# A change to a kernel

A Trainium2 kernel in raw Bass. Each change is traced through the code before it is run; then its result is given, and at the end why.

## The inputs

From the reference program:

~~~python
D_MODEL = 1024
BATCH = 1
SEQ = 512
DEPTH = 1
CHUNK = 64
Q_BLOCK = 128
DA_HEADS = 4
DA_HEAD_DIM = 64
DA_WIDTH = DA_HEADS * 2 * DA_HEAD_DIM
SB_HEADS = 8
SB_HEAD_DIM = 64
SB_WIDTH = SB_HEADS * SB_HEAD_DIM
MIX_WIDTH = DA_WIDTH + SB_WIDTH
IN_WIDTH = 3 * DA_WIDTH + 3 * SB_WIDTH
REL_BUCKETS = 32
REL_MAX_DIST = 128
N_GROUPS = 4
EXPERTS_PER_GROUP = 8
N_EXPERTS = N_GROUPS * EXPERTS_PER_GROUP
TOP_K = 2
EXPERT_HIDDEN = 512
MOE_BLOCK = 256
EPS = 1e-6
CTX_LEN = 256
GRID_W = 64
FOURIER_GROUPS = 4
FOURIER_GROUP_DIM = 128
FOURIER_WIDTH = FOURIER_GROUPS * FOURIER_GROUP_DIM
MLA_HEADS = 8
QK_NOPE_DIM = 64
QK_ROPE_DIM = 32
V_HEAD_DIM = 64
Q_LORA_RANK = 256
KV_LORA_RANK = 128
MIX_WIDTH_2 = FOURIER_WIDTH + MLA_HEADS * V_HEAD_DIM
KV_COL = FOURIER_WIDTH + Q_LORA_RANK
IN_WIDTH_2 = FOURIER_WIDTH + Q_LORA_RANK + KV_LORA_RANK + QK_ROPE_DIM
D_FF = -(-8 * D_MODEL // (3 * 256)) * 256
ROPE_BASE = 10000.0
NORM_EPS = 1e-6
_drawn_inputs = setup_inputs
def setup_inputs(seed=0):
    out = dict(first_inputs(seed))
    for name, value in second_inputs(seed + 1).items():
        if name != "x":
            out[name + "_2"] = value
    return out
def setup_inputs(seed=0):
    import zlib
    import numpy as np
    out = dict(_drawn_inputs(seed))
    spreads = {}
    factors = {'qn_g': 2.677,
     'kn_g': 3.153,
     'lam_q1': 62.068,
     'sb_out_g': 2.824,
     'b_router_g': 53.608,
     'b_router_e': 6.544,
     'ctx_2': 3.155,
     'g_q_a_2': 8.0,
     'g_kv_a_2': 2.978,
     'lam_k2': 2.77,
     'subln_g': 4.071,
     'g_ffn': 2.86,
     'b_ada_2': 3.83,
     'g_post_mix_2': 4.877,
     'g_pre_ffn_2': 3.261,
     'g_post_ffn_2': 4.54}
    for name, (base, spread) in spreads.items():
        noise = np.random.default_rng([zlib.crc32(name.encode()), seed]).standard_normal(out[name].shape)
        drawn = base * np.exp(spread * noise) if base else spread * noise
        out[name] = __import__('jax').numpy.asarray(drawn.astype(out[name].dtype))
    for name, factor in factors.items():
        out[name] = (out[name] * factor).astype(out[name].dtype)
    return out
~~~

## The kernel

This version passes the check below. Parts that the changes do not touch are left out, as marked.

~~~python
from contextlib import ExitStack
import numpy as np
import concourse.bass as bass
from concourse import mybir
F32 = mybir.dt.float32
F32R = mybir.dt.float32r
SBUF_BYTES = 229376
I32 = mybir.dt.int32
ALU = mybir.AluOpType
ACT = mybir.ActivationFunctionType
AX = mybir.AxisListType.X
EPS = 1e-6
# ... lines 13 to 39 left out
def mm(e, o, l, r, first, last):
    return e.matmul(o, l, r, start=first, stop=last, skip_group_check=True)
# ... lines 42 to 53 left out
def body(nc, ctx, I, out):
# ... lines 55 to 60 left out
    def again(name, shape, on, at=0):
# ... lines 62 to 66 left out
    B1 = sb("B1", [128, 4096])
    B23 = sb("B23", [128, 12288])
    B2, B3 = B23[:, 0:4096], B23[:, 4096:12288]
    TO = sb("TO", [128, 4096])
    TMP = sb("TMP", [128, 4096])
    CST = sb("CST", [128, C_END])
# ... lines 73 to 77 left out
    ps = ctx.enter_context(nc.psum_tensor("ps", [128, 8, 512], F32))
    psf = ps[:, :, :].rearrange("p b n -> p (b n)")
    P = [ps[:, b, :] for b in range(8)]
# ... lines 81 to 84 left out
    ident = CST[:, C_ID:C_ID + 128]
    blk = CST[:, C_BLK:C_BLK + 128]
    ones = CST[:, C_ONE:C_ONE + 128]
    ntri = CST[:, C_NTRI:C_NTRI + 128]
    none = CST[:, C_NONE:C_NONE + 128]
    stri = CST[:, C_STRI:C_STRI + 128]
    rev = CST[:, C_REV:C_REV + 128]
    iota = CST[:, C_IOTA:C_IOTA + 128]
    iexp = CST[:, C_IE:C_IE + 32]
    thr, thh = CST[:, C_THR:C_THR + 7], CST[:, C_THH:C_THH + 7]
    i99 = CST[:, C_I99:C_I99 + 8]
    perm = CST[:, C_PERM:C_PERM + 128]
    tok = CST[:, C_TOK:C_TOK + 4]
    fold, fold_t = (CST[:, C_FOLD + 32 * k:C_FOLD + 32 * k + 32] for k in range(2))
    at = [0]
# ... lines 100 to 103 left out
    g_attn, g_ffn, g_pre, g_pref, g_post, g_postf = (prm(8) for _ in range(6))
    qg, kg, sbg, slg, kvg = (prm(1) for _ in range(5))
# ... lines 106 to 121 left out
    mx, nm, zz, rz = (prm(6) for _ in range(4))
    S = prm(8).rearrange("p (j t) -> p j t", j=2)
# ... lines 124 to 126 left out
    xn = B1[:, :].rearrange("p (t n) -> p t n", t=4)
    junk, JX = TMP[:, 0:1024], TMP[:, 1024:2048]
    OHB = TMP[0:32, 3072:3712]
    brs = B3[0:4, 6144:6784]
    HH, HL = (again(n, [128, 8, 512], o) for n, o in (("HH", "B23"), ("HL", "TO")))
    dq, dk, sq, sk = (B3[:, 2048 * m:2048 * m + 2048].rearrange("p (m n) -> p m n", m=4) for m in range(4))
    dv = B1[:, 0:2048].rearrange("p (t n) -> p t n", t=4)
    sv = B1[:, 2048:4096].rearrange("p (t n) -> p t n", t=4)
    INIT = B1[0:64, 0:2 * NCOL].rearrange("p (n w) -> p n w", w=2)
# ... lines 136 to 139 left out
    TB = TO[:, 0:2048].rearrange("p (h n) -> p h n", h=4)
    SSQ = B2[:, 3584:4096]
    OD = TO[:, 2048:4096].rearrange("p (t n) -> p t n", t=4)
    CS = MISC[:, 0:256].rearrange("p (k r) -> p k r", r=32)
    lj, jk = MISC[:, 256:320], MISC[:, 320:448]
    ce = small[:, 0:16].rearrange("p (k r) -> p k r", r=2)
    AD = [TMP[:, 2048 + 512 * g:2560 + 512 * g] for g in range(2)] + [B2[:, 2048 + 512 * g:2560 + 512 * g] for g in range(2)]
    Z0 = small[:, 32:48]
    E = [[TMP[:, 1024 * k + 512 * j:1024 * k + 512 * j + 512] for j in range(2)] for k in range(3)]
    WT = [TMP[:, 3072 + 512 * k:3584 + 512 * k] for k in range(2)]
    DA = [(qt, h) for qt in (3, 2, 1, 0) for h in range(4)]
    oT = B3[:, 4096:6144].rearrange("p (m n) -> p m n", m=4)
    LP = [TMP[:, 1280 * k:1280 * k + 1280] for k in range(2)]
    AE = [TMP[:, 2560:3840], ring[:, 4, 2560:3840], ring[:, 0, 0:1280]]
    LH = [again(f"LH{k}", [128, 1280], "ring", SLOT * 4 + 1280 * k) for k in range(2)]
    LL = [again(f"LL{k}", [128, 1280], "TMP", 1280 * k) for k in range(2)]
    TRI = again("TRI", [128, 256], "TMP", 3840)
    ntr, nor = TRI[:, 0:128], TRI[:, 128:256]
    off = [0, 512, 896, 1152]
    grp = [(0, 512), (512, 896), (896, 1280)]
    split = [(0, 512), (512, 896), (896, 1152)]
    blocks = [[0], [1], [2, 3]]
    odv = TO[:, 2048:4096].rearrange("p (g n) -> p g n", n=128)
    OHD, OLD = again("OHD", [128, 4, 512], "B23"), again("OLD", [128, 4, 512], "B1", 2048)
    OHS, OLS = again("OHS", [128, 4, 512], "B23", 4096 + 6144), again("OLS", [128, 4, 512], "B23", 4096 + 4096)
    WO = [(0, 2), (0, 3), (0, 0), (0, 1), (1, 0), (1, 1), (1, 2), (1, 3)]
    WO_BANKS = [[0, 1, 2, 3], [6, 7, 4, 5]]
    h2T = B3[:, 0:4096].rearrange("p (c n) -> p c n", c=8)
    LT = TMP[:, 3584:4096]
    OH = [B2[:, 512 * k:512 * k + 512].rearrange("p (t n) -> p t n", t=4) for k in range(2)]
    OHX = B2[:, 1024:1536].rearrange("p (t n) -> p t n", t=4)
    XT = [B2[:, 1536 + 1024 * k:2560 + 1024 * k].rearrange("p (c n) -> p c n", c=8) for k in range(2)]
    SL = TMP[0:64, 0:512]
    HG = [TMP[0:64, 512 + 512 * k:1024 + 512 * k] for k in range(2)]
    HT = [TMP[:, 1536 + 256 * k:1792 + 256 * k].rearrange("p (f n) -> p f n", f=4) for k in range(2)]
    YH, YL = again("YH", [128, 1024], "TMP", 2048), again("YL", [128, 1024], "TMP", 3072)
    XG = B2[:, 0:1024]
    OHT = [again(f"OHT{k}", [128, 512], "B23", 1024 + 2560 * k) for k in range(2)]
    TAB = MISC[:, 0:2 * NCOL].rearrange("p (n w) -> p n w", w=2)
    PAIR = MISC[:, 112:112 + NE].rearrange("p (n w) -> p n w", w=2)
    SRC = MISC[:, 96:112].rearrange("p (t j w) -> p t j w", t=4, j=2)
    gate = SRC[:, :, :, 1].rearrange("p t j -> p j t")
    IDX = SMI[:, 12:28]
    place_of = LW[:, 0:512]
    hcT = TO[:, 0:2048].rearrange("p (c n) -> p c n", c=8)
    crows = TO[:, 2048:4096].rearrange("p (t n) -> p t n", t=2)
    SI = SMI[:, 0:8].rearrange("p (j t) -> p j t", j=2)
    itf = small[:, 56:57]
    ss_b, eps_b = small[:, 61:62], small[:, 62:63]
    dat = [0]
    def tmp(*shape):
        n = int(np.prod(shape))
# ... lines 192 to 203 left out
    WX = [B3[:, 0:4096], B2, ring[:, 3, :]]
# ... lines 205 to 216 left out
    hT = B1[:, :].rearrange("p (c n) -> p c n", c=8)
    DR = [B2[:, 128 * k:128 * k + 128] for k in range(4)]
    FT = B3[:, 0:1281]
    FCOS, FSIN = [FT[:, 257 * k:257 * k + 257] for k in range(2)], [FT[:, 514 + 255 * k:769 + 255 * k] for k in range(2)]
    FMID = FT[0:1, 1024:1281]
    CW, SW = B3[:, 2048:2560], B3[:, 2560:3072]
    Vv = B3[:, 4352:7424].rearrange("p (t n) -> p t n", t=6)
    KV = B3[:, 7424:7936]
    catT = B2.rearrange("p (c n) -> p c n", c=8)
    HTH, HTL = again("HTH", [128, 8, 512], "ring", SLOT * 2), again("HTL", [128, 8, 512], "B1")
# ... lines 227 to 248 left out
    AM = [B3[0:1, 1408:1536], B3[0:1, 1536:1664]]
    PT = [B[:, 0:3072].rearrange("p (k n) -> p k n", k=6) for B in (B1, B3)]
# ... lines 251 to 254 left out
    WH = [again(f"WH{k}", [128, 2048], o, 0) for k, o in enumerate(("B1", "TO"))]
    WL = [again(f"WL{k}", [128, 2048], o, 2048) for k, o in enumerate(("B1", "TO"))]
    xn3 = B3[:, 4096:8192].rearrange("p (t n) -> p t n", t=4)
# ... lines 258 to 272 left out
    I_WO = len(items)
    items += [I["w_o"][h] for h in range(2)]
    I_EXP = len(items)
    use = []
# ... lines 277 to 281 left out
    item_of = {u: I_EXP + n for n, u in enumerate(use)}
# ... lines 283 to 305 left out
    FIRST_SLOTS, LAST_SLOTS, LEAVE_TO = [NSLOT + 3, 1, 2, 0, 4, NSLOT + 2, NSLOT + 1, 3, NSLOT], {i1: NSLOT + 3, i1 + 1: 1, i1 + 2: 2, iw: 0, i0: 1}, I_EXP + 61
    where, before, landed = [], [], []
# ... lines 308 to 310 left out
    for i in range(len(items)):
        if i < I_EXP:
            line_up = [early[i]]
        if i == I_EXP:
            line_up = FIRST_SLOTS
        if I_EXP + 9 <= i < iw:
# ... lines 317 to 328 left out
        before.append(max([j for j in range(i) if where[j] == k], default=None))
# ... lines 330 to 333 left out
    def slot_at(i, lo, hi):
        k = where[i]
        return ring[:, k, lo:hi] if k < NSLOT else (B3[:, 0:4096], B3[:, 4096:8192], TO, MORE)[k - NSLOT][:, lo:hi]
    def slot(i, n, cols, at=0):
# ... lines 338 to 360 left out
    da_s, da_max, da_exp, da_w, da_T, da_wt, da_o, od_out = (
        sem(n) for n in ("da_s", "da_max", "da_exp", "da_w", "da_T", "da_wt", "da_o", "od_out"))
# ... lines 363 to 365 left out
    sbn_act, sbn_mm, sbn_out, od_sq, od_rs, od_nrm, od_T, od_hi, od_lo, so_hi, so_lo = (
        sem(n) for n in ("sbn_act", "sbn_mm", "sbn_out", "od_sq", "od_rs", "od_nrm", "od_T", "od_hi", "od_lo", "so_hi", "so_lo"))
    wo_hi, wo_lo, wo_mm, x1 = (sem(n) for n in ("wo_hi", "wo_lo", "wo_mm", "x1"))
    h2_sq, h2_rs, h2_T, h2c_act, h2c_dve, h2n, lg_mm, lg_cp, lg_T, rt_step, ms_set, rank_mm, s0_set = (
        sem(n) for n in ("h2_sq", "h2_rs", "h2_T", "h2c_act", "h2c_dve", "h2n", "lg_mm", "lg_cp", "lg_T", "rt_step", "ms_set", "rank_mm", "s0_set"))
# ... lines 371 to 382 left out
    spent = x_in + [prm_in, cst_in, ohb_in, brow_out, tbr_in, zero_out, eps_set, x_rstd, x_sq, xs_act, xn_act, xn_dve, qg_set, brow_mm, brow_cp,
                    xT_mm, hT_hi, hT_lo, proj_hi, proj_lo, proj_mm, dn_act, dn_mm, dqk_out, dv_out, sq_out, sk_out, sv_out,
                    tb_set, lam_dot, lam_exp, lam_set, cs_exp, cs_set, da_s, da_max, da_exp, da_w, da_q, da_r, da_T, da_wt, da_o, od_out,
                    ada_mm, ada_row, ada_T, ada_mod, tri_set, sb_z, sb_log, sb_relu, sb_lsel, sb_split, sb_s, sb_exp,
                    sb_asel, sb_oT, sbn_act, sbn_mm, sbn_out, od_sq, od_rs, od_nrm, od_T, od_hi, od_lo, so_hi, so_lo, wo_hi, x1,
                    sb_o, wo_lo, wo_mm, h2_sq, h2_rs, h2_T, h2c_act, h2c_dve, lg_mm, lg_cp, lg_T]
    again_ = iter(spent)
    ft_in, rope_in, out_done = (next(again_) for n in ("ft_in", "rope_in", "out_done"))
    xo_act, xo_T, hT_dve, hT_act = (next(again_) for n in ("xo_act", "xo_T", "hT_dve", "hT_act"))
    qa_mm, qa_act, qa_dve, qn_mm, kv_mm, kr_act, kvn_act, kvn_mm, kvn_dve = (
        next(again_) for n in ("qa_mm", "qa_act", "qa_dve", "qn_mm", "kv_mm", "kr_act", "kvn_act", "kvn_mm", "kvn_dve"))
    qr_mm, q_dve, q_act, kr_mm, kr_dve, pos_mm, pos_act, pos_dve, tu_mm, tu_dve = (
        next(again_) for n in ("qr_mm", "q_dve", "q_act", "kr_mm", "kr_dve", "pos_mm", "pos_act", "pos_dve", "tu_mm", "tu_dve"))
    v_mm, v_act, k_mm, k_dve, k_act, kr_pool = (next(again_) for n in ("v_mm", "v_act", "k_mm", "k_dve", "k_act", "kr_pool"))
    gr_out, gm_in, gf_in, cw_mm, cw_cp, fi_mm, fi_cp, eo_set, fc_mm, fc_cp, ft_mm, ft_cp, fo_cp = (
        next(again_) for n in ("gr_out", "gm_in", "gf_in", "cw_mm", "cw_cp", "fi_mm", "fi_cp", "eo_set", "fc_mm", "fc_cp", "ft_mm", "ft_cp", "fo_cp"))
    ml_s, ml_max, ml_e, ml_n, ml_T, ml_pt, ml_o, ml_cat = (
        next(again_) for n in ("ml_s", "ml_max", "ml_e", "ml_n", "ml_T", "ml_pt", "ml_o", "ml_cat"))
    wout_mm, gm_act, gm_dve, x3_act, x3n = (next(again_) for n in ("wout_mm", "gm_act", "gm_dve", "x3_act", "x3n"))
    h3_T, h3_act, h3_dve, h3_hi, h3_lo = (next(again_) for n in ("h3_T", "h3_act", "h3_dve", "h3_hi", "h3_lo"))
    w1_hi, w1_lo, w0_hi, w0_lo, ht0_hi, ht_hi, ht_lo = (
        next(again_) for n in ("w1_hi", "w1_lo", "w0_hi", "w0_lo", "ht0_hi", "ht_hi", "ht_lo"))
    wo2_hi, wo2_lo, ct_hi, ct_lo = (next(again_) for n in ("wo2_hi", "wo2_lo", "ct_hi", "ct_lo"))
    gu_last, last_mm, gf_u = (sem(n) for n in ("gu_last", "last_mm", "gf_u"))
    ws_hi, ws_lo, gu_mm, sg_act, at_dve, as_hi, as_lo, down_mm, gf_act, gf_dve = (
        next(again_) for n in ("ws_hi", "ws_lo", "gu_mm", "sg_act", "at_dve", "as_hi", "as_lo", "ffn_down_mm", "gf_act", "gf_dve"))
    def consumed(j):
        if j in ada_of:
            return ada_mm, ada_of[j] + 1
        if j < I_WO:
            return proj_lo, 4 * I_PROJ.index(j) + 4
        if j < I_EXP:
            return wo_lo, 4 * (j - I_WO) + 4
        if j < I_OUT and j in (i1, iw, i0):
            return (kv_mm, 3) if j == i1 else (k_mm, 4) if j == iw else (fi_mm, 4)
        if j < I_OUT:
            x, part = use[j - I_EXP]
            return (up_half, up_mm, dn_half, dn_mm2)[part], x // 2 + 1 if part >= 2 else x + 1
        if j < I_GU:
            return wout_mm, 6 + 2 * (j - I_OUT)
        if j < I_DN:
            return ws_lo, 2 * (j - I_GU) + 2
        return ws_lo, 22 + 2 * (j - I_DN) + 2
    def passes(step):
        def go(e):
            n = e.alloc_register("passes")
            e.reg_load(n, SMI[0:1, 8:9])
            with e.If_ne(n, 0):
                with e.Fori(0, e.snap(n, min_val=1, max_val=NOVF)):
                    step(e)
        return go
    def sp_pass(e):
        for s in (go_dve, go_pe, go_act):
            e.sem_inc(s, 1)
        e.wait_ge(ov_dve, 1)
        x = e.value_load(icell[:, 0:1], min_val=0, max_val=NE - 1)
        for h, w_in in enumerate((ov_wa, ov_wb)):
# ... lines 440 to 444 left out
    def sync(e):
        def load(i):
            n = items[i].shape[1:]
            to = slot_at(i, 0, n[0]) if len(n) == 1 else slot_at(i, 0, 4096).rearrange("p (r n) -> p r n", r=2)
            e.dma_start(to, items[i]).then_inc(slot_in[where[i]], 16)
        for t in range(4):
            e.dma_start(X[:, t, :], I["x"][0, 128 * t:128 * t + 128, :]).then_inc(x_in[t], 16)
        e.dma_start(slot_at(0, 0, 1024), items[0][:, 0:1024]).then_inc(unit0_in, 16)
        e.dma_start(PRM[:, 0:N_PARAM], I["PRM"]).then_inc(prm_in, 16)
        e.dma_start(slot_at(0, 1024, 4096), items[0][:, 1024:4096]).then_inc(slot_in[where[0]], 16)
        for i in range(1, 4):
            load(i)
        e.wait_ge(brow_cp, 2)
        e.dma_start(bdram, brs).then_inc(brow_out, 16)
        e.wait_ge(brow_out, 16)
        for i in range(4, I_ADA[8]):
            e.wait_ge(*consumed(before[i]))
            load(i)
        e.wait_ge(proj_mm, 24)
        for h in range(4):
            e.dma_start(TB[:, h, :], bass.AP(tensor=bdram.tensor, offset=640 * h, ap=[[1, 128], [1, 512]])).then_inc(tbr_in, 16)
        e.wait_ge(sb_o, 4)
        e.wait_ge(dn_mm, 8)
        load(I_ADA[8])
        load(I_ADA[9])
        for i in range(I_ADA[10], I_EXP):
            e.wait_ge(*consumed(before[i]))
            load(i)
        load(I_EXP)
        for i in range(I_EXP + 1, I_EXP + 5):
            e.wait_ge(*consumed(before[i]))
            load(i)
        e.wait_ge(wo_mm, 32)
        load(I_EXP + 5)
        load(I_EXP + 6)
        load(I_EXP + 7)
        e.wait_ge(lg_mm, 1)
        load(I_EXP + 8)
        e.wait_ge(h2n, 4)
        e.dma_start(xndram.rearrange("(t p) n -> p t n", p=128), xn).then_inc(xn_out, 16)
        for i in range(I_EXP + 9, i0):
            if i == I_EXP + 48:
                e.wait_ge(up_mm, 12)
                for s in spent:
                    e.sem_clear(s)
                e.nop().then_inc(cleared, 1)
            if i == I_EXP + 72:
                e.wait_ge(*consumed(last_in_TO))
                e.dma_start(crows, I["ctx_2"][0].rearrange("(t p) n -> p t n", p=128)).then_inc(ctx_in, 16)
            e.wait_ge(*consumed(before[i]))
            load(i)
        e.wait_ge(dn_mm2, NE // 2 - 1)
        e.wait_ge(si_set, 1)
        passes(sp_pass)(e)
        e.nop().then_inc(ov_done, 1)
        e.dma_start(FT, I["FT"]).then_inc(ft_in, 16)
        for n, g in enumerate((GPm, GPf)):
            e.dma_start(gdram[n].rearrange("(k p) -> p k", p=128), g, allow_slow_non_contiguous=True).then_inc(gr_out, 16)
        e.wait_ge(*consumed(before[i0]))
        load(i0)
        e.wait_ge(tail_mm, 16)
        e.dma_start(TMP[:, 3072:4096], I["ROPE"]).then_inc(rope_in, 16)
        e.wait_ge(*consumed(before[I_OUT]))
        load(I_OUT)
# ... lines 509 to 512 left out
        e.wait_ge(*consumed(before[I_OUT + 1]))
        load(I_OUT + 1)
        e.wait_ge(tu_dve, 10)
        e.dma_start(gpf, gdram[1:2].to_broadcast([128, 1024])).then_inc(gf_in, 16)
        for i in range(I_OUT + 2, len(items)):
            e.wait_ge(*consumed(before[i]))
            load(i)
# ... lines 520 to 560 left out
    def pe_pass(e):
# ... lines 562 to 574 left out
        e.wait_ge(ov_wa, 16)
        e.wait_ge(ov_wb, 16)
        for c in range(8):
            for j, r in enumerate((64, 0)):
                m = mm(e, P[2][r:r + 64, :], XX[:, c, :], WXU[c // 4][:, j, c % 4, :], c == 0, c == 7)
        m.then_inc(ov_pe, 1)
        e.wait_ge(ov_dve, 3)
        for f in range(4):
            m = e.transpose(P[4][:, 64 * f:64 * f + 64], HX[:, 128 * f:128 * f + 128], ident[0:64, 0:64])
        m.then_inc(ov_pe, 1)
        e.wait_ge(ov_dve, 4)
        e.wait_ge(ov_w2, 16)
        for f in range(4):
            for h in range(2):
                m = mm(e, P[6][64 * h:64 * h + 64, :], TX[:, f, :], WX2[:, h, f, :], f == 0, f == 3)
        m.then_inc(ov_pe, 1)
        e.wait_ge(ov_dve, 5)
        e.wait_ge(ov_act, 2)
        for k in range(4):
            for h in range(2):
                m = mm(e, P[2 * k + h], OGT[64 * h:64 * h + 64, 128 * k:128 * k + 128], YX[64 * h:64 * h + 64, :], True, True)
        m.then_inc(ov_pe, 1)
    def tensor(e):
        e.wait_ge(cst_in, 16)
        for k in range(4):
            if k == 2:
                e.wait_ge(xn_act, 1)
            else:
                e.wait_ge(xn_dve, (1, 2, 0, 3)[k])
            for c in range(8):
                t = e.transpose(P[c][:, 128 * k:128 * k + 128], xn[:, k, 128 * c:128 * c + 128], ident)
                if k == 3:
                    t.then_inc(xT_mm, 1)
        def ada_product(b):
            w, o = slot(I_ADA[b], 8, 512), P[7 if b < 6 else 5]
            if b:
                e.wait_ge(ada_mod, 2 * b - 1)
            else:
                e.wait_ge(cs_set, 4)
                e.wait_ge(brow_cp, 2)
            e.wait_ge(slot_in[where[I_ADA[b]]], landed[I_ADA[b]])
            for c in range(8):
                m = mm(e, o[32 * (c % 4):32 * (c % 4) + 32, :], CS[:, c, :], w[:, c, :], c < 4, c >= 4)
            m.then_inc(ada_mm, 1)
        def ada_turn(b):
            e.wait_ge(ada_row, b + 1)
            o, d = P[7 if b < 6 else 5], AD[b % 2 + 2 * (b // 6)]
# ... lines 622 to 729 left out
                               AE[x % 3][:, off[c]:off[c] + 512 - 128 * c], c == 0, c == 3)
                t.then_inc(sb_o, 1)
        def wo_norm(m):
            if m:
                e.wait_ge(sbn_act, 3 * m - 1)
            if m == 2:
                e.wait_ge(od_out, 1)
            e.wait_ge(sbn_act, 3 * m + 1)
            mm(e, P[6 + m // 2], blk, SSQ, True, True).then_inc(sbn_mm, 1)
        def turn_rows(n):
            if n:
                e.wait_ge(od_lo, n)
            else:
                e.wait_ge(ada_mod, 23)
            e.wait_ge(od_nrm, n + 1)
            qt = 3 - n
            for m in range(4):
                t = e.transpose(P[5][:, 128 * m:128 * m + 128], OD[:, qt, 128 * m:128 * m + 128], ident)
            t.then_inc(od_T, 1)
        def out_part(n, k):
            h, u = WO[n]
            hi, lo = (w[n % 2][:, :].rearrange("p (c n) -> p c n", c=2) for w in (UH, UL))
            rh, rl = (OHD, OLD) if u < 2 else (OHS, OLS)
            if n == 0 and k % 2 == 0:
                e.wait_ge(da_max, 30 + k)
            if k == 0:
                if n < 2:
                    e.wait_ge(so_lo, 2 * n + 2)
                if n == 2:
                    e.wait_ge(od_lo, 4)
                if n == 4:
                    e.wait_ge(od_out, 4)
                    e.wait_ge(da_wt, 16)
                e.wait_ge(wo_lo, n + 1)
            for c in range(2):
                q = slice(128 * k, 128 * k + 128)
                m = three(e, P[WO_BANKS[h][k]], rh[:, 2 * (u % 2) + c, q], rl[:, 2 * (u % 2) + c, q], hi[:, c, :], lo[:, c, :],
                          n % 4 == 0 and c == 0, n % 4 == 3 and c == 1)
            m.then_inc(wo_mm, 1)
        e.wait_ge(dqk_out, 8)
        e.wait_ge(sb_exp, 24)
        def da_scores(i):
            qt, h = DA[i]
            w, p = 128 * qt + 128, 2 * (i % 2)
            if i >= 2:
                e.wait_ge(da_max, 2 * (i - 2) + 2)
            for j in range(2):
                m = mm(e, P[p + j][:, 0:w], dq[64 * j:64 * j + 64, h, 128 * qt:128 * qt + 128], dk[64 * j:64 * j + 64, h, 0:w], True, True)
            m.then_inc(da_s, 1)
        for i in range(18):
            if i == 0:
                da_scores(0)
                da_scores(1)
            elif i == 1:
                da_scores(2)
            else:
                qt, h = DA[i - 2]
                b = 6 + qt % 2
                if i >= 3:
                    e.wait_ge(da_wt, i - 2)
                e.wait_ge(da_w, 2 * (i - 2) + 2)
                for c in range(qt + 1):
                    t = e.transpose(P[4][:, 128 * c:128 * c + 128], E[(i - 2) % 3][0][:, 128 * c:128 * c + 128], ident)
                t.then_inc(da_T, 1)
                if i + 1 < 16:
                    da_scores(i + 1)
                if i >= 15:
                    out_part(0, i - 15)
                if i == 2:
                    e.wait_ge(sb_oT, 4)
                if h == 0 and qt == 2:
                    e.wait_ge(sbn_act, 5)
                if h == 0 and qt < 2:
                    e.wait_ge(od_out, 2 - qt)
                if h == 0 and qt == 1:
                    e.wait_ge(sbn_act, 11)
                e.wait_ge(da_wt, i - 1)
                m = acc(e, P[b][:, 128 * h:128 * h + 128],
                        [(WT[i % 2][:, 128 * c:128 * c + 128], dv[:, c, 128 * h:128 * h + 128]) for c in range(qt + 1)])
                m.then_inc(da_o, 1)
            if i in ADA_DA:
                ada_product(ADA_DA[i])
            if i - 1 in ADA_DA:
                ada_turn(ADA_DA[i - 1])
            if i in (1, 3, 6, 8):
                wo_norm((1, 3, 6, 8).index(i))
            if i in (12, 16):
                turn_rows(i // 4 - 3)
        out_part(0, 3)
        turn_rows(2)
        out_part(1, 0)
        out_part(1, 1)
        out_part(1, 2)
        turn_rows(3)
        out_part(1, 3)
        for n in range(2, 8):
            for k in range(4):
                out_part(n, k)
        def idle_products(n):
            for _ in range(n):
                mm(e, P[3], ones, CST[:, 0:512], True, True)
        for c in range(8):
            if c == 0:
                e.wait_ge(x1, 8)
            for k in range(4):
                t = e.transpose(P[c][:, 128 * k:128 * k + 128], X[:, k, 128 * c:128 * c + 128], ident)
            t.then_inc(h2_T, 1)
        for c in range(8):
            e.wait_ge((h2c_dve, h2c_act)[c % 2], c // 2 + 1)
            m = mm(e, P[0][64 * (c % 2):64 * (c % 2) + 64, :], WR[:, c, :], h2T[:, c, :], c < 2, c >= 6)
        m.then_inc(lg_mm, 1)
        e.wait_ge(lg_cp, 1)
        for k in range(4):
            t = e.transpose(P[1][:, 128 * k:128 * k + 128], LT[:, 128 * k:128 * k + 128], ident)
        t.then_inc(lg_T, 1)
        idle_products(7)
        e.wait_ge(ms_set, 1)
        mm(e, P[2][:, 0:32], stri, MS[:, 0, :], True, True)
        mm(e, P[2][:, 32:160], ones, MS[:, 0:1, :].to_broadcast([128, 4, 32]), True, True)
        mm(e, P[2][:, 32:128], stri, MS[:, 1:4, :], False, True)
        for q in range(1, 4):
            m = mm(e, P[2][:, 32 * q + 32:160], ones, MS[:, q:q + 1, :].to_broadcast([128, 4 - q, 32]), False, True)
# ... lines 852 to 997 left out
        mm(e, P[2][:, 256:512], ones, LW[:, 0:256], True, True).then_inc(cx_mm, 1)
# ... lines 999 to 1030 left out
        mm(e, P[6], ones, QSQ[0], True, False)
        mm(e, P[6], ones, QSQ[1], False, True).then_inc(qn_mm, 1)
# ... lines 1033 to 1052 left out
        mm(e, P[6], ones, KSQ, True, True).then_inc(kvn_mm, 1)
# ... lines 1054 to 1129 left out
        def scores(i):
            h, qt, p = i // 4, i % 4, 2 * (i % 2)
            if i >= 2:
                e.wait_ge(ml_e, i - 1)
            mm(e, P[p], QB[h][:, 128 * qt:128 * qt + 128], KB[h][:, 0:512], True, True)
            mm(e, P[p + 1][:, 0:256], QB[h][:, 128 * qt:128 * qt + 128], KB[h][:, 512:768], True, True).then_inc(ml_s, 1)
# ... lines 1136 to 1265 left out
    def scalar(e):
# ... lines 1267 to 1273 left out
        e.dma_start(CST[:, :], I["CST"]).then_inc(cst_in, 16)
# ... lines 1275 to 1307 left out
        for n in range(16):
            if n == 1:
                e.wait_ge(zero_set, 2)
                e.dma_start(tdram.rearrange("(s n) w -> s (n w)", s=CAP), B1[0:64, 0:2 * NCOL]).then_inc(zero_out, 16)
# ... lines 1312 to 1339 left out
        for i in range(9):
# ... lines 1341 to 1343 left out
            if j >= 0:
                if j:
                    e.wait_ge(dn_mm, j)
                e.wait_ge(proj_mm, 17 + j)
                e.activation(NORM[0], P[6], ACT.Square).then_inc(dn_act, 1)
            if i < 8:
                logs(i, 2)
            if j >= 0:
                if j:
                    e.wait_ge(dqk_out, j)
                e.wait_ge(dn_mm, j + 1)
                ln(NORM[1], P[7], 64).then_inc(dn_act, 1)
                e.wait_ge(dn_act, 3 * j + 2)
                rsqrt(NORM[1]).then_inc(dn_act, 1)
                exps(j, 2)
            for g in (1, 0):
                if i < 8:
                    logs(i, g)
                if j >= 0:
                    exps(j, g)
            if i < 7:
                proj_high(17 + i)
        def wo_high(n):
            h, u = WO[n]
            if n % 4 == 0:
                e.wait_ge(slot_in[where[I_WO + h]], landed[I_WO + h])
            if n < 2:
                e.wait_ge(proj_mm, 24)
            else:
                e.wait_ge(wo_mm, 4 * n - 4)
            e.activation(UH[n % 2][:, :].rearrange("p (c n) -> p c n", c=2), slot(I_WO + h, 8, 512)[:, 2 * u:2 * u + 2, :],
                         ACT.Copy).then_inc(wo_hi, 1)
        def so_norm(m):
            if m:
                e.wait_ge(sbn_out, m)
            else:
                e.wait_ge(dqk_out, 8)
            e.wait_ge(sbn_mm, m + 1)
            ln(LW[:, 0:512], P[6 + m // 2], 64).then_inc(sbn_act, 1)
            e.wait_ge(sbn_act, 3 * m + 2)
            rsqrt(LW[:, 0:512]).then_inc(sbn_act, 1)
        def so_square(m):
            if m:
                e.wait_ge(sbn_mm, m)
            e.wait_ge(sb_oT, m + 1)
            e.activation(SSQ, oT[:, m, :], ACT.Square).then_inc(sbn_act, 1)
        def so_high(m):
            e.wait_ge(sbn_out, m + 1)
            e.activation(OHS[:, m, :], oT[:, m, :], ACT.Copy).then_inc(so_hi, 1)
        def od_rms(n):
            r = slice(12 - 4 * n, 16 - 4 * n)
            e.wait_ge(od_sq, 4 * n + 4)
            ln(rso[:, r], sso[:, r], 128).then_inc(od_rs, 1)
            e.wait_ge(od_rs, 2 * n + 1)
            rsqrt(rso[:, r]).then_inc(od_rs, 1)
        def od_high(n):
            qt = 3 - n
            e.wait_ge(od_T, n + 1)
            e.activation(OHD[:, :, 128 * qt:128 * qt + 128], P[5].rearrange("p (m n) -> p m n", m=4), ACT.Identity, scale=slg).then_inc(od_hi, 1)
        e.wait_ge(lam_set, 3)
        e.wait_ge(sb_o, 4)
        for i in range(18):
            y = i - 2
            if y >= 0:
                qt, h = DA[y]
                w = 128 * qt + 128
# ... lines 1410 to 1412 left out
                e.activation(WT[y % 2][:, 0:w], P[4][:, 0:w], ACT.Copy).then_inc(da_wt, 1)
            if i < 16:
                w, k = 128 * DA[i][0] + 128, i % 3
                e.wait_ge(da_max, 2 * i + 2)
                for j in range(2):
                    e.activation(E[k][j][:, 0:w], E[k][j][:, 0:w], ACT.Exp, bias=mx[:, 2 * k + j:2 * k + j + 1], scale=-1.0,
                                 accum_out=zz[:, k:k + 1] if j else Z0[:, i:i + 1]).then_inc(da_exp, 1)
            if y >= 0 and h == 3:
                e.wait_ge(da_o, y + 1)
                e.wait_ge(da_r, 4 - qt)
                for g in range(4):
                    r = slice(128 * g, 128 * g + 128)
                    a = e.activation(OD[:, qt, r], P[6 + qt % 2][:, r], ACT.Copy, scale=Z0[:, y - 3 + g:y - 2 + g])
                a.then_inc(od_out, 1)
            if i in (2, 4, 7, 9):
                so_norm((2, 4, 7, 9).index(i))
            if i in (0, 2, 4, 7):
                so_square((0, 2, 4, 7).index(i))
            if i in (4, 6, 9, 11):
                so_high((4, 6, 9, 11).index(i))
            if i in (7, 11, 15):
                od_rms(i // 4 - 1)
            if i in (13, 17):
                od_high((i - 13) // 4)
            if i in (12, 14):
                wo_high(i // 2 - 6)
        od_high(2)
        od_rms(3)
        od_high(3)
        for n in range(2, 8):
            wo_high(n)
        e.wait_ge(mod_set, 6)
        for k in range(4):
            e.wait_ge(x1, 5 + k)
            e.activation(junk, X[:, k, :], ACT.Square, accum_out=ss[:, k:k + 1]).then_inc(h2_sq, 1)
            e.wait_ge(h2_sq, k + 1)
        ln(rs, ss, 1024).then_inc(h2_rs, 1)
        e.wait_ge(h2_rs, 1)
        rsqrt(rs).then_inc(h2_rs, 1)
        for c in range(1, 8, 2):
            e.wait_ge(h2_T, c + 1)
            e.activation(h2T[:, c, :], P[c], ACT.Identity, scale=g_ffn[:, c:c + 1]).then_inc(h2c_act, 1)
        e.wait_ge(h2_rs, 2)
        for k in range(4):
            e.activation(xn[:, k, :], X[:, k, :], ACT.Identity, scale=rs[:, k:k + 1]).then_inc(h2n, 1)
        e.wait_ge(eg_sub, 1)
        e.activation(eg, eg, ACT.Exp).then_inc(eg_exp, 1)
        e.wait_ge(e2_sub, 1)
        e.activation(e2, e2, ACT.Exp).then_inc(eg_exp, 1)
        def y_high(p, h):
            e.wait_ge((dn_half, dn_mm2)[h], p + 1)
            e.activation(YH[:, 512 * h:512 * h + 512], P[6 + h], ACT.Copy, scale=PAIR[:, p, 1:2]).then_inc(yh_set, 1)
        e.wait_ge(si_set, 1)
        for x in range(NE):
            if x == 24:
                ln_exp_table()
                e.wait_ge(ctx_in, 16)
                for k in range(2):
                    e.activation(TO[:, 0:1024], crows[:, k, :], ACT.Square, accum_out=sso[:, k:k + 1]).then_inc(cr_act, 1)
                    e.wait_ge(cr_act, k + 1)
                ln(rso[:, 0:2], sso[:, 0:2], 1024).then_inc(cr_act, 1)
                e.wait_ge(cr_act, 3)
                rsqrt(rso[:, 0:2]).then_inc(cr_act, 1)
            if x:
                e.wait_ge(up_hg, x)
            e.wait_ge(up_mm, x + 1)
            e.activation(SL, P[2 + x % 2][64:128, :], ACT.Silu).then_inc(up_sl, 1)
# ... lines 1480 to 1624 left out
        for i in range(34):
# ... lines 1626 to 1641 left out
            if y >= 0:
                h, qt = y // 4, y % 4
# ... lines 1644 to 1649 left out
                e.activation(PT[h % 2][:, :, 128 * qt:128 * qt + 128], psf[:, 2048:2816].rearrange("p (c n) -> p c n", c=6),
# ... lines 1651 to 1782 left out
    def vector(e):
# ... lines 1784 to 1821 left out
        for n in range(16):
# ... lines 1823 to 1833 left out
            if n == 1:
# ... lines 1835 to 1845 left out
                e.tensor_copy(TRI[:, :], CST[:, C_NTRI:C_NTRI + 256]).then_inc(tri_set, 1)
# ... lines 1847 to 1858 left out
        for i in range(10):
            for g in (2, 1, 0):
# ... lines 1861 to 1870 left out
                if g == 2 and 1 <= i <= 8:
                    j = i - 1
                    e.wait_ge(dn_act, 3 * j + 3)
                    times((dq, dk)[j // 4][:, j % 4, :], P[6], (qg, kg)[j // 4], NORM[1], ALU.mult).then_inc(dqk_out, 1)
# ... lines 1875 to 1883 left out
        def so_low(m):
            e.wait_ge(so_hi, m + 1)
            minus(OLS[:, m, :], oT[:, m, :], OHS[:, m, :]).then_inc(so_lo, 1)
# ... lines 1887 to 1893 left out
        def od_normed(n):
            o = odv[:, 12 - 4 * n:16 - 4 * n, :]
            e.wait_ge(od_rs, 2 * n + 2)
            e.tensor_tensor(o, o, rso[:, 12 - 4 * n:16 - 4 * n].unsqueeze(2).to_broadcast([128, 4, 128]), ALU.mult).then_inc(od_nrm, 1)
        def od_low(n):
            q = slice(128 * (3 - n), 512 - 128 * n)
            e.wait_ge(od_hi, n + 1)
            times(OLD[:, :, q], P[5].rearrange("p (m n) -> p m n", m=4), slg, OHD[:, :, q], ALU.subtract).then_inc(od_lo, 1)
        def wo_low(n):
            h, u = WO[n]
            hi, lo = (x[n % 2][:, :].rearrange("p (c n) -> p c n", c=2) for x in (UH, UL))
            e.wait_ge(wo_hi, n + 1)
            minus(lo, slot(I_WO + h, 8, 512)[:, 2 * u:2 * u + 2, :], hi).then_inc(wo_lo, 1)
        e.wait_ge(tbr_in, 64)
        e.memset(TB[0:64, :, 0:64], -NEG).then_inc(tb_set, 1)
        e.wait_ge(tb_set, 1)
        for i in range(17):
            if i < 16:
                qt, h = DA[i]
                w, k, p = 128 * qt + 128, i % 3, 2 * (i % 2)
                if i >= 3:
                    e.wait_ge(da_T, i - 2)
                e.wait_ge(da_s, i + 1)
                for j in range(2):
                    e.tensor_tensor_reduce(E[k][j][:, 0:w], P[p + j][:, 0:w], TB[:, h, w - 1::-1], 1.0, 3e38,
                                           ALU.add, ALU.min, mx[:, 2 * k + j:2 * k + j + 1]).then_inc(da_max, 1)
            if i - 1 in ADA_DA:
                ada_rows(ADA_DA[i - 1])
            if i >= 1:
                y = i - 1
                w, k = 128 * DA[y][0] + 128, y % 3
                r1 = rz[:, k:k + 1]
                e.wait_ge(da_exp, 2 * y + 2)
                e.reciprocal(r1, zz[:, k:k + 1]).then_inc(da_q, 1)
                e.wait_ge(da_q, y + 1)
                times(r1, r1, nlam, Z0[:, y:y + 1], ALU.mult).then_inc(da_w, 1)
                e.wait_ge(da_w, 2 * y + 1)
                times(E[k][0][:, 0:w], E[k][1][:, 0:w], r1, E[k][0][:, 0:w], ALU.add).then_inc(da_w, 1)
                if y % 4 == 3:
                    e.reciprocal(Z0[:, y - 3:y + 1], Z0[:, y - 3:y + 1]).then_inc(da_r, 1)
            if i - 1 in ADA_DA:
                ada_cols(ADA_DA[i - 1])
            if i in (3, 5, 8, 10):
                so_gain((3, 5, 8, 10).index(i))
            if i in (5, 7, 10, 12):
                so_low((5, 7, 10, 12).index(i))
            if i == 14:
                od_low(0)
            if i in (6, 10, 14):
                od_squares((i - 6) // 4)
            if i in (8, 12, 16):
                od_normed((i - 8) // 4)
            if i in (13, 15):
                wo_low((i - 13) // 2)
        od_low(1)
        od_squares(3)
        od_low(2)
        od_normed(3)
        od_low(3)
        for n in range(2, 10):
            if n < 8:
                wo_low(n)
            if n == 2:
                e.wait_ge(ada_mod, 24)
                step = Steps(e, mod_set)
                step(e.tensor_scalar(Am, MOD[:, 8:16, :], 1.0, None, ALU.add))
                step(e.tensor_tensor(Am, Am, g_pre.unsqueeze(2).to_broadcast([128, 8, 2]), ALU.mult))
                step(e.tensor_scalar(Af, MOD[:, 32:40, 0], 1.0, None, ALU.add))
                step(e.tensor_tensor(Af, Af, g_pref, ALU.mult))
                step(e.tensor_tensor(GPm, MOD[:, 16:24, 0], g_post, ALU.mult))
                step(e.tensor_tensor(GPf, MOD[:, 40:48, 0], g_postf, ALU.mult))
            if n in (5, 9):
                h = n // 4 - 1
                for k in range(4):
                    xs = X[:, k, 512 * h:512 * h + 512]
                    e.wait_ge(wo_mm, 16 * h + 12 + k + 1)
                    e.tensor_tensor(xs, P[WO_BANKS[h][k]], xs, ALU.add).then_inc(x1, 1)
        for c in range(0, 8, 2):
            e.wait_ge(h2_T, c + 1)
            e.tensor_scalar(h2T[:, c, :], P[c], g_ffn[:, c:c + 1], None, ALU.mult).then_inc(h2c_dve, 1)
        step = Steps(e, rt_step)
        irs = tmp(4)
        e.wait_ge(h2_rs, 2)
        step(e.reciprocal(irs, rs))
        step(e.tensor_tensor(L2, mid(brt, 4), bc(irs, 36), ALU.mult))
        e.wait_ge(lg_mm, 1)
        e.tensor_copy(LT, P[0]).then_inc(lg_cp, 1)
        def tt(o, a, b, op):
            step(e.tensor_tensor(o, a, b, op))
        def red(o, a, op):
            step(e.tensor_reduce(o, a, AX, op))
        def first_max(l, n):
            top, eq, hot, ix = tmp(4), tmp(4, n), tmp(4, n), tmp(4)
            red(top, l, ALU.max)
            tt(eq, l, bc(top, n), ALU.is_equal)
            tt(eq, eq, mid(i99[:, 0:n], 4), ALU.mult)
            red(ix, eq, ALU.min)
            tt(hot, mid(i99[:, 0:n], 4), bc(ix, n), ALU.is_equal)
            return top, hot
        pl = P[1].rearrange("p (t n) -> p t n", t=4)
# ... lines 1994 to 2407 left out
def constants():
# ... lines 2409 to 2450 left out
    return {"CST": c, "OHB": ohb, "FT": ft, "ROPE": np.tile(rope, (4, 1))}
# ... lines 2452 to 2502 left out
    arrays, I = {}, {}
# ... lines 2504 to 2510 left out
        I[n] = nc.dram_tensor(f"in_{n}", a.shape, mybir.dt.from_np(a.dtype), kind="ExternalInput").ap()
# ... lines 2512 to 2515 left out
~~~

## The check

Each version is built for the chip and then run in the instruction-level simulator with its race detector on. The run must end, and the outputs must be finite and agree with the reference within bounds. A version can fail by a data race, a semaphore race, a deadlock, NaN or inf, wrong values, a read of memory that it has not written, or a refusal by the build. The simulator fills memory that was never written with NaN and refuses most reads of bytes that still belong to an earlier tile. The race detector takes semaphore waits and drains, with what follows from them, as order. Queue order serves between TensorE's matmuls and transposes, except in the row-tile case below; on another engine it does not order a compute instruction's write after an earlier compute instruction's read, whatever the distance. It also counts as data races, when nothing orders them, two engines on one PSUM bank and 32-partition quadrant, reads included; two matmuls from different row tiles of one tiling mode into one bank and quadrant; and two Pool instructions in which different Q7 cores both read or both write the same 16 partitions, the cores being counted from each operand's start partition. A wait on an engine's compute instruction covers its earlier compute instructions. Most reads of SBUF or PSUM bytes last written under another tensor's name are refused, padding included.

## Change 1, to the kernel above

~~~diff
--- before.py
+++ after.py
@@ -162,9 +162,9 @@
     odv = TO[:, 2048:4096].rearrange("p (g n) -> p g n", n=128)
     OHD, OLD = again("OHD", [128, 4, 512], "B23"), again("OLD", [128, 4, 512], "B1", 2048)
     OHS, OLS = again("OHS", [128, 4, 512], "B23", 4096 + 6144), again("OLS", [128, 4, 512], "B23", 4096 + 4096)
-    WO = [(0, 2), (0, 3), (0, 0), (0, 1), (1, 0), (1, 1), (1, 2), (1, 3)]
+    WO = [(0, 2), (0, 3), (1, 2), (1, 3), (0, 0), (0, 1), (1, 0), (1, 1)]
     WO_BANKS = [[0, 1, 2, 3], [6, 7, 4, 5]]
-    h2T = B3[:, 0:4096].rearrange("p (c n) -> p c n", c=8)
+    h2T = B1[:, :].rearrange("p (c n) -> p c n", c=8)
     LT = TMP[:, 3584:4096]
     OH = [B2[:, 512 * k:512 * k + 512].rearrange("p (t n) -> p t n", t=4) for k in range(2)]
     OHX = B2[:, 1024:1536].rearrange("p (t n) -> p t n", t=4)
@@ -412,7 +412,7 @@
         if j < I_WO:
             return proj_lo, 4 * I_PROJ.index(j) + 4
         if j < I_EXP:
-            return wo_lo, 4 * (j - I_WO) + 4
+            return wo_lo, 2 * (j - I_WO) + 6
         if j < I_OUT and j in (i1, iw, i0):
             return (kv_mm, 3) if j == i1 else (k_mm, 4) if j == iw else (fi_mm, 4)
         if j < I_OUT:
@@ -471,15 +471,20 @@
             e.wait_ge(*consumed(before[i]))
             load(i)
         load(I_EXP)
-        for i in range(I_EXP + 1, I_EXP + 5):
+        for i in (I_EXP + 1, I_EXP + 2):
+            e.wait_ge(*consumed(before[i]))
+            load(i)
+        e.wait_ge(da_max, 32)
+        load(I_EXP + 8)
+        e.wait_ge(od_T, 4)
+        load(I_EXP + 5)
+        e.wait_ge(wo_mm, 16)
+        load(I_EXP + 6)
+        for i in (I_EXP + 3, I_EXP + 4):
             e.wait_ge(*consumed(before[i]))
             load(i)
         e.wait_ge(wo_mm, 32)
-        load(I_EXP + 5)
-        load(I_EXP + 6)
         load(I_EXP + 7)
-        e.wait_ge(lg_mm, 1)
-        load(I_EXP + 8)
         e.wait_ge(h2n, 4)
         e.dma_start(xndram.rearrange("(t p) n -> p t n", p=128), xn).then_inc(xn_out, 16)
         for i in range(I_EXP + 9, i0):
@@ -750,21 +755,24 @@
             h, u = WO[n]
             hi, lo = (w[n % 2][:, :].rearrange("p (c n) -> p c n", c=2) for w in (UH, UL))
             rh, rl = (OHD, OLD) if u < 2 else (OHS, OLS)
-            if n == 0 and k % 2 == 0:
-                e.wait_ge(da_max, 30 + k)
+            if n == 0:
+                e.wait_ge(da_max, (30, 32, 16, 16)[k])
+            if n < 2 and k == 2:
+                e.wait_ge(so_lo, 2 * n + 2)
+                e.wait_ge(wo_lo, n + 1)
             if k == 0:
-                if n < 2:
-                    e.wait_ge(so_lo, 2 * n + 2)
                 if n == 2:
-                    e.wait_ge(od_lo, 4)
-                if n == 4:
                     e.wait_ge(od_out, 4)
                     e.wait_ge(da_wt, 16)
+                if n == 4:
+                    e.wait_ge(od_lo, 4)
                 e.wait_ge(wo_lo, n + 1)
+            if n == 2 and k == 3:
+                e.wait_ge(od_lo, 4)
             for c in range(2):
                 q = slice(128 * k, 128 * k + 128)
                 m = three(e, P[WO_BANKS[h][k]], rh[:, 2 * (u % 2) + c, q], rl[:, 2 * (u % 2) + c, q], hi[:, c, :], lo[:, c, :],
-                          n % 4 == 0 and c == 0, n % 4 == 3 and c == 1)
+                          u == 2 and c == 0, u == 1 and c == 1)
             m.then_inc(wo_mm, 1)
         e.wait_ge(dqk_out, 8)
         e.wait_ge(sb_exp, 24)
@@ -774,7 +782,8 @@
             if i >= 2:
                 e.wait_ge(da_max, 2 * (i - 2) + 2)
             for j in range(2):
-                m = mm(e, P[p + j][:, 0:w], dq[64 * j:64 * j + 64, h, 128 * qt:128 * qt + 128], dk[64 * j:64 * j + 64, h, 0:w], True, True)
+                o = P[p + j][:, 0:w] if i < 8 else P[i % 2][:, 256 * j:256 * j + w]
+                m = mm(e, o, dq[64 * j:64 * j + 64, h, 128 * qt:128 * qt + 128], dk[64 * j:64 * j + 64, h, 0:w], True, True)
             m.then_inc(da_s, 1)
         for i in range(18):
             if i == 0:
@@ -793,8 +802,10 @@
                 t.then_inc(da_T, 1)
                 if i + 1 < 16:
                     da_scores(i + 1)
-                if i >= 15:
-                    out_part(0, i - 15)
+                if 12 <= i < 16:
+                    out_part(i // 2 - 6, 2 + i % 2)
+                if i >= 16:
+                    out_part(0, i - 16)
                 if i == 2:
                     e.wait_ge(sb_oT, 4)
                 if h == 0 and qt == 2:
@@ -815,14 +826,14 @@
                 wo_norm((1, 3, 6, 8).index(i))
             if i in (12, 16):
                 turn_rows(i // 4 - 3)
-        out_part(0, 3)
         turn_rows(2)
         out_part(1, 0)
         out_part(1, 1)
-        out_part(1, 2)
+        for k in range(3):
+            out_part(2, k)
         turn_rows(3)
-        out_part(1, 3)
-        for n in range(2, 8):
+        out_part(2, 3)
+        for n in range(3, 8):
             for k in range(4):
                 out_part(n, k)
         def idle_products(n):
@@ -1365,12 +1376,12 @@
                 proj_high(17 + i)
         def wo_high(n):
             h, u = WO[n]
-            if n % 4 == 0:
+            if u == 2:
                 e.wait_ge(slot_in[where[I_WO + h]], landed[I_WO + h])
             if n < 2:
                 e.wait_ge(proj_mm, 24)
             else:
-                e.wait_ge(wo_mm, 4 * n - 4)
+                e.wait_ge(wo_mm, 6 if n == 2 else 4 * n - 4)
             e.activation(UH[n % 2][:, :].rearrange("p (c n) -> p c n", c=2), slot(I_WO + h, 8, 512)[:, 2 * u:2 * u + 2, :],
                          ACT.Copy).then_inc(wo_hi, 1)
         def so_norm(m):
@@ -1434,12 +1445,13 @@
                 od_rms(i // 4 - 1)
             if i in (13, 17):
                 od_high((i - 13) // 4)
-            if i in (12, 14):
-                wo_high(i // 2 - 6)
+            if i in (10, 12):
+                wo_high(i // 2 - 5)
         od_high(2)
         od_rms(3)
+        wo_high(2)
         od_high(3)
-        for n in range(2, 8):
+        for n in range(3, 8):
             wo_high(n)
         e.wait_ge(mod_set, 6)
         for k in range(4):
@@ -1453,6 +1465,7 @@
             e.wait_ge(h2_T, c + 1)
             e.activation(h2T[:, c, :], P[c], ACT.Identity, scale=g_ffn[:, c:c + 1]).then_inc(h2c_act, 1)
         e.wait_ge(h2_rs, 2)
+        e.wait_ge(lg_mm, 1)
         for k in range(4):
             e.activation(xn[:, k, :], X[:, k, :], ACT.Identity, scale=rs[:, k:k + 1]).then_inc(h2n, 1)
         e.wait_ge(eg_sub, 1)
@@ -1915,7 +1928,8 @@
                     e.wait_ge(da_T, i - 2)
                 e.wait_ge(da_s, i + 1)
                 for j in range(2):
-                    e.tensor_tensor_reduce(E[k][j][:, 0:w], P[p + j][:, 0:w], TB[:, h, w - 1::-1], 1.0, 3e38,
+                    z = P[p + j][:, 0:w] if i < 8 else P[i % 2][:, 256 * j:256 * j + w]
+                    e.tensor_tensor_reduce(E[k][j][:, 0:w], z, TB[:, h, w - 1::-1], 1.0, 3e38,
                                            ALU.add, ALU.min, mx[:, 2 * k + j:2 * k + j + 1]).then_inc(da_max, 1)
             if i - 1 in ADA_DA:
                 ada_rows(ADA_DA[i - 1])
@@ -1943,15 +1957,16 @@
                 od_squares((i - 6) // 4)
             if i in (8, 12, 16):
                 od_normed((i - 8) // 4)
-            if i in (13, 15):
-                wo_low((i - 13) // 2)
+            if i in (11, 13):
+                wo_low((i - 11) // 2)
         od_low(1)
         od_squares(3)
         od_low(2)
         od_normed(3)
+        wo_low(2)
         od_low(3)
         for n in range(2, 10):
-            if n < 8:
+            if 2 < n < 8:
                 wo_low(n)
             if n == 2:
                 e.wait_ge(ada_mod, 24)
@@ -1962,11 +1977,11 @@
                 step(e.tensor_tensor(Af, Af, g_pref, ALU.mult))
                 step(e.tensor_tensor(GPm, MOD[:, 16:24, 0], g_post, ALU.mult))
                 step(e.tensor_tensor(GPf, MOD[:, 40:48, 0], g_postf, ALU.mult))
-            if n in (5, 9):
-                h = n // 4 - 1
+            if n >= 8:
+                h = n - 8
                 for k in range(4):
                     xs = X[:, k, 512 * h:512 * h + 512]
-                    e.wait_ge(wo_mm, 16 * h + 12 + k + 1)
+                    e.wait_ge(wo_mm, 8 * h + 20 + k + 1)
                     e.tensor_tensor(xs, P[WO_BANKS[h][k]], xs, ALU.add).then_inc(x1, 1)
         for c in range(0, 8, 2):
             e.wait_ge(h2_T, c + 1)
~~~

### Trace

1. Hunks, in order.
- `WO` is reordered to n=0..7 = (0,2),(0,3),(1,2),(1,3),(0,0),(0,1),(1,0),(1,1). `h2T` moves from `B3[:, 0:4096]` to all of `B1`.
- `consumed` for the w_o items becomes `wo_lo` 6 and 8.
- `sync`: loads I_EXP+8 (B3 low), +5 (TO) and +6 (B3 high) are issued earlier, after `da_max` 32, `od_T` 4 and `wo_mm` 16.
- `out_part`: new waits per n and k, and start/stop keyed on u.
- `da_scores`: for i >= 8 both outputs go to one bank, `P[i % 2]`, at columns 256*j.
- DA loop: out_parts at i=12..17; the tail is reordered.
- `wo_high`: slot wait at u == 2, reuse wait `wo_mm` 6 for n=2, earlier placement.
- `scalar`: `lg_mm` 1 is awaited before `xn`.
- `vector`: reads `P[i % 2]` for i >= 8; `wo_low` moves; `x1` thresholds become 8h+21+k.

2. w_o order and its counts. Issue order on TensorE is (0,k2), (0,k3), (1,k2), (1,k3) at i=12..15, then (0,k0), (0,k1) at i=16, 17, then (1,k0), (1,k1), then n=2 k0..k2, turn_rows(3), n=2 k3, then n=3..7. Part six is the last of n=0, so `wo_mm` 6 frees `UH[0]` for n=2. Part eight is the last of n=1, so 4*3-4 = 8 frees `UH[1]` for n=3. n=4 waits 12, which is n=2 finished. h=0 is last used at n=5: parts 21..24, matching 20+k+1. h=1 ends at 29..32, matching 28+k+1. `consumed` gives 6 for h=0 (n=5 is the sixth low part) and 8 for h=1. All counts close.

3. Accumulation flags. h=0 is visited with u = 2,3,0,1 and h=1 with the same order. `u == 2 and c == 0` is the first product in each bank and `u == 1 and c == 1` the last. Each bank holds one group, and 512 columns fill it, so no other group's bits are cleared. Closed.

4. Are out_part's banks free? Bank 2 and bank 3 take (0,k2) and (0,k3) after `da_max` 16, which is vector having read scores i=0..7. Scores from i=8 use only banks 0 and 1. (0,k0) waits 30, covering i=14 in bank 0; (0,k1) waits 32, covering i=15 in bank 1. For n=2, k0..k2 use banks 6, 7, 4 after `od_out` 4 and `da_wt` 16; k3 uses bank 5 after `od_lo` 4. These hold.

5. Scores, buffer reuse between iterations. i=8 writes bank 0 after `e.wait_ge(da_max, 2 * (i - 2) + 2)` = 14, which covers i=6's reads of banks 0 and 1. i=9 writes bank 1 after 16. i=10 writes bank 0 after 18, which is i=8 read. For i >= 8, qt is 1 or 0, so w is 256 or 128, and columns 256*j to 256*j+w stay inside the 512. Vector reads the same slices. Iteration-to-iteration reuse closes.

6. Scores, inside one iteration. Before the change the two products of an iteration went to `P[p + j]`, two banks. Now, at i=8 (qt=1, h=0, w=256), the code issues
- j=0: `dq[0:64, 0, 128:256]`, `dk[0:64, 0, 0:256]` into `P[0][:, 0:256]`,
- j=1: `dq[64:128, 0, 128:256]`, `dk[64:128, 0, 0:256]` into `P[0][:, 256:512]`.
The contraction rows are partitions 0-63 for j=0 and 64-127 for j=1. By the Trainium skill (TensorE: Matmul & The Clock Gate), the row position of a tile follows the operands' start partition, so these are row tiles (0,0) and (64,0) of one 64-row mode, and such matmuls run concurrently. Both outputs cover 128 partitions of bank 0, all four quadrants.

7. Is something ordering the pair? `for j in range(2)` contains only the `mm`; `m.then_inc(da_s, 1)` follows the second, and no wait stands between them. Could TensorE queue order serve? The check excepts row tiles from that rule. Could disjoint columns save it? The Trainium skill's PSUM page states that different row tiles cannot access one bank at the same time, that software must order them, and that the collision goes by bank and quadrant, not by address; it measured an error at four or more fp32 columns per matmul. Here there are 256. The pair is therefore an unordered conflict, and it recurs for all of i=8..15. `da_scores(8)` is issued in trip i=7 (`if i + 1 < 16: da_scores(i + 1)`).

8. Could an earlier hunk fail before trip 7? The first new out_part is trip 12, the first moved `wo_high` is scalar trip 10, and the early loads need `da_max` 32. None precedes score 8. One suspicion remains about the earlier `wo_high(0)`: scalar stalls at the end of trip 10 until w_o[0] lands, which stalls TensorE within trip 11 at `da_wt` 10. A cycle would need the item that occupied its slot, or the slot of a load ahead of it on `sync`, to be consumed by an ada product in trip 11 or later. `ADA_DA` and `early` are left out, so this stays open; it lies later than step 7 in any case.

9. Early loads. I_EXP+8 goes to `B3[:, 0:4096]`, where `dq` and `dk` lived; `da_max` 32 implies every `da_s`, so their readers are done. I_EXP+5 goes to TO: TB's last reader is within `da_max` 32, and `od_T` 4 follows the last read of OD, itself after `od_nrm` 4 and `od_sq` 16. I_EXP+6 goes to `B3[:, 4096:8192]`, holding OLS and OHS; of the out_parts only n=0..3 read them and `wo_mm` 16 covers those. The slots differ from each other, so per-slot landed counts are unaffected. The places of `UH` and `UL` are left out, so their overlap cannot be tested.

10. `h2T` in B1. Its first write waits for `h2_T`, which follows `x1` 8 and so `wo_mm` 32; `dv` and `OLD` are finished by then. `xn` overwrites the same bytes from ScalarE only after `e.wait_ge(lg_mm, 1)`, which follows all eight reads of `h2T`. The xndram store still waits for `h2n` 4. Closed.

11. Tail order for a cycle. `wo_high(2)` needs part six, issued in trip 17. n=2 k0 needs `wo_lo` 3, from `wo_low(2)`, placed before `od_low(3)`. turn_rows(3) needs `od_lo` 3 and `od_nrm` 4, both ahead of `wo_low(2)` on vector. n=2 k3 needs `od_lo` 4, which needs `od_hi` 4, and scalar issues `od_high(3)` after `wo_high(2)`. No cycle.

12. Weighing. The first fault met is the pair of score products at i=8, present on every schedule because nothing stands between them; the open slot question in step 8 is only possible and comes later. The values would likely be right in program order, since the columns are disjoint. The forecast is a data race reported on PSUM bank 0 between the j=0 and j=1 row tiles.

Verdict before the run: it fails with a data race (chance of passing: 4 in 100).

### Result

The version failed with a data race.

~~~text
PsumBankConflict: PSUM bank conflict (core 0): PE WRITE(ps) and the earlier PE WRITE(ps) both use PSUM bank 0, partitions 0-31, and nothing orders them: the earlier instruction is PE instruction #987 and engine PE is only synchronized with PE instructions through #969. PSUM collision: two Tensor Engine matmuls from different row tiles (stationary operands at SBUF partitions 0 and 64, tiling mode 64x128) write the same PSUM bank quadrant (partitions 0-127 and 0-127) without ordering. The PE array runs different row tiles of one tiling mode concurrently; on trn2 this is NRT error 1004 (PSUM_COLLISION) at 4 or more fp32 columns per matmul and silently wrong sums at 1-2 columns.
Prior Instruction I-5785 :  PE Matmult wait:S[da_max]>=14 out=[dt.float32@ps_set:[[4096, 128], [1, 256]]] in=[dt.float32@B23_52_set+6144:[[12288, 64], [1, 256]], dt.float32@B23_52_set+4224:[[12288, 64], [1, 128]]] start_tensor_calc=True stop_tensor_calc=True tile_size=(64, 128) tile_position=(0, 0) 
Current Instruction I-5786 :  PE Matmult out=[dt.float32@ps_set+256:[[4096, 128], [1, 256]]] in=[dt.float32@B23_52_set+792576:[[12288, 64], [1, 256]], dt.float32@B23_52_set+790656:[[12288, 64], [1, 128]]] start_tensor_calc=True stop_tensor_calc=True tile_size=(64, 128) tile_position=(64, 0)  update:S[da_s]++1
~~~

## Trying a fix

Step 7 found it: I-5785, waiting `da_max` 14, is score 8's j=0 product (row tile 0); I-5786 is j=1 (row tile 64, column 256), both in bank 0. The repair must order each pair from i=8 on; a completion wait inside keeps banks 2 and 3 free.

~~~diff
--- before.py
+++ after.py
@@ -785,4 +785,7 @@
                 o = P[p + j][:, 0:w] if i < 8 else P[i % 2][:, 256 * j:256 * j + w]
                 m = mm(e, o, dq[64 * j:64 * j + 64, h, 128 * qt:128 * qt + 128], dk[64 * j:64 * j + 64, h, 0:w], True, True)
+                if i >= 8 and j == 0:
+                    m.then_inc(da_s, 1)
+                    e.wait_ge(da_s, 2 * i - 7)
             m.then_inc(da_s, 1)
         for i in range(18):
@@ -1927,5 +1930,5 @@
                 if i >= 3:
                     e.wait_ge(da_T, i - 2)
-                e.wait_ge(da_s, i + 1)
+                e.wait_ge(da_s, i + 1 if i < 8 else 2 * i - 6)
                 for j in range(2):
                     z = P[p + j][:, 0:w] if i < 8 else P[i % 2][:, 256 * j:256 * j + w]
~~~

Score 8 raises `da_s` to 9 and waits for it before j=1 raises it to 10; vector waits for 10. Score 15 ends at 24, as 2 * 15 - 6 requires. The wait counts only a product already issued, so it adds no cycle. A left-out user of `da_s` would miscount, though none is likely. The larger risk is a fault hidden until now: the earlier `wo_high` against left-out slots and the places of `UH` and `UL`. Chance of passing: 72 in 100.

The patched version passed the check.

The run confirms that the split wait orders each pair and that the counts 2i - 7 and 2i - 6 agree; on a chip it was not run. This cures the fault. It gives up the overlap of the two products within scores 8 to 15 and keeps the early out_parts. "The repair must order each pair" is too strong: separate banks would also part the two tiles. The forecast guessed at left-out users of `da_s`; the pass shows no harm from any. No other printed place needs the same repair.

## Why change 1 failed

The deciding rule comes from the check and from the Trainium skill's page PSUM — Partial Sum Buffer: queue order does not serve across different row tiles of one tiling mode that write one bank and quadrant, and the conflict goes by bank and quadrant, so disjoint columns do not help. Before the change, `P[p + j]` gave the two products separate banks.

A chip would be harmed: that page measured error 1004 for such writes at four or more fp32 columns per matmul. This kernel on a chip: not run.

The trace in hindsight. The verdict and its forecast were right. Steps 6 and 7 decided it, and both hold. The recount agrees for `wo_mm` 6, 8, 12 and 16, for parts 21..24 and 29..32, and for `da_wt` 10 in trip 11. Step 8 left a possible cycle open because `ADA_DA` and `early` are left out, and step 9 left the places of `UH` and `UL` open. The first run stopped before it could settle either. The patched version keeps `wo_high` at scalar trips 10 and 12 and the early loads, and it passed, so neither a cycle nor an unsafe overlap shows there.

To carry over. When a change packs matmul outputs into one PSUM bank, compare the start partitions of their operands: different row tiles of one tiling mode need separate banks or quadrants, or a wait or an explicit drain between them, even if the columns are disjoint.
